# Two-layer trunk mixing bidirectional delta-rule scans and banded attention over 256 tokens

A Trainium2 kernel in Tile, and a series of changes to it. Each change is traced through the code, then its result is given.

The kernel runs `DEPTH` = 2 layers over 256 tokens; in each layer `gemm` streams weights through `wload` and `wsplit` into split F32R products in PSUM, `scan` makes eight passes of a bidirectional chunked recurrence, and `attend` makes eight passes of banded attention. Their results go through `mix_split` into slices 0 to 15 of `MH` and `ML`, which the output gemms read. `run` interleaves Python generators and so fixes the program order; each call ends only when all its generators are exhausted. The framework derives every semaphore from that order and hands a tag's slot to the next tile once the accesses of the earlier tile are done. Per partition the SBUF pools take 13.3 KiB (`cp`), 12 (`wrp`), 16 (`wsp`), 96.4 (`sp`) and 64 (`big`), together 201.7 KiB, each tag counting its largest tile times its `bufs`.

## The inputs

The reference program's inputs, by name, type and shape:

~~~text
x: float32 [1, 256, 2048]
positions: int32 [1, 256]
norm_g: float32 [2, 2048]
w_in: float32 [2, 2048, 6848]
shift_mu: float32 [2, 2, 3264]
w0: float32 [2, 2, 1024]
decay_up: float32 [2, 2, 96, 1024]
a0: float32 [2, 2, 1024]
iclr_up: float32 [2, 2, 96, 1024]
k_k: float32 [2, 1024]
k_a: float32 [2, 1024]
r_k: float32 [2, 16, 64]
lnx_g: float32 [2, 1024]
lnx_b: float32 [2, 1024]
sink: float32 [2, 16]
w_out: float32 [2, 2048, 2048]
final_g: float32 [2048]
~~~

## The kernel

This version passes the check below.

~~~python
from contextlib import ExitStack
import numpy as np
import concourse.bass as bass
import concourse.tile as tile
from concourse import mybir
from concourse._compat import with_exitstack
F32 = mybir.dt.float32
F32R = mybir.dt.float32r
F16 = mybir.dt.float16
U8 = mybir.dt.uint8
I32 = mybir.dt.int32
AF = mybir.ActivationFunctionType
ALU = mybir.AluOpType
AX = mybir.AxisListType
PSUM = bass.MemoryType.PSUM
D = 2048
T = 256
DEPTH = 2
RW = 1024
NKT = D // 128
NP = 8
RANK = 96
NORM_EPS = 1e-6
LNX_EPS = 64e-5
CHUNK = 64
NC = T // CHUNK
DECAY_C = -0.5 * float(np.exp(-0.5))
NEG = -1e30
P_NG, P_MU0, P_MU1, P_KK, P_KA, P_RK, P_LG, P_LB, P_A0 = 0, 16, 42, 68, 76, 84, 92, 100, 108
P_N = 124
NSH = 26
def _layout():
    names = ["ident", "ones", "bones", "bones2", "cen", "trif", "trib", "gmf", "gmb"]
    off = {n: 128 * i for i, n in enumerate(names)}
    n = 128 * len(names)
    off["band"] = n
    n += 512
    off["inv"] = n
    off["sgn"] = n + 1
    n += 2
    off["lvl"] = n
    n += 64 * len(LEVELS)
    off["eye"] = n
    return off, n + 64
MAGIC = 12582912.0
PI_IN = 3.1415925
def split_const(v, bits, n):
    parts = []
    rest = float(v)
    for i in range(n):
        q = 2.0 ** (int(np.floor(np.log2(abs(rest)))) - bits + 1)
        p = np.round(rest / q) * q if i < n - 1 else float(np.float32(rest))
        parts.append(float(p))
        rest -= p
    return parts
LEVELS = [1, 2, 4, 8, 16, 32]
C_OFF, C_N = _layout()
C_KEEP = C_OFF["lvl"]
def make_consts():
    c = np.zeros((128, C_N), np.float32)
    r = np.arange(128)
    blk = (r[:, None] // 64 == r[None, :] // 64).astype(np.float32)
    put = lambda n, v: c.__setitem__((slice(None), slice(C_OFF[n], C_OFF[n] + v.shape[1])), v)
    put("ident", np.eye(128, dtype=np.float32))
    put("ones", np.ones((128, 128), np.float32))
    put("bones", blk)
    put("bones2", 2.0 * blk)
    put("cen", np.eye(128, dtype=np.float32) - blk / 64.0)
    j, t = r[:, None], r[None, :]
    put("trif", (blk * (j <= t) * DECAY_C).astype(np.float32))
    put("trib", (blk * (j >= t) * DECAY_C).astype(np.float32))
    jj, tt = (r % 64)[:, None], np.arange(64)[None, :]
    put("gmf", np.concatenate([jj < tt, jj <= tt], 1).astype(np.float32))
    put("gmb", np.concatenate([jj > tt, jj >= tt], 1).astype(np.float32))
    band = np.zeros((128, 2, 256), np.float32)
    i, k = r[:, None], r[None, :]
    band[:, 0, 128:] = np.where(k <= i, 0.0, NEG)
    band[:, 1, :128] = np.where(k >= i, 0.0, NEG)
    put("band", band.reshape(128, 512))
    import jax.numpy as jnp
    inv = np.asarray(jnp.power(10000.0, -jnp.arange(32, dtype=jnp.float32) / 32))
    c[:, C_OFF["inv"]] = inv[r % 32]
    c[:, C_OFF["sgn"]] = np.where(r % 64 < 32, -1.0, 1.0)
    m = np.zeros((128, len(LEVELS), 2, 32), np.float32)
    row = r % 64
    cols = np.arange(64)
    for li, b in enumerate(LEVELS):
        lo = cols[(cols // b) % 2 == 0]
        up = cols[(cols // b) % 2 == 1]
        m[:, li, 0] = row[:, None] // b == lo[None, :] // b + 1
        m[:, li, 1] = row[:, None] // b == up[None, :] // b - 1
    put("lvl", m.reshape(128, -1))
    put("eye", (row[:, None] == cols[None, :]).astype(np.float32))
    return c
@with_exitstack
def hybrid_trunk_kernel(ctx, tc, xT, wi, wv, wo, par, fing, dup, iup, sink, pos, cst, out):
    nc = tc.nc
    V, A, G, PE, SY = nc.vector, nc.scalar, nc.gpsimd, nc.tensor, nc.sync
    def pool(name, bufs, **kw):
        return ctx.enter_context(tc.tile_pool(name=name, bufs=bufs, **kw))
    cp = pool("cp", 1)
    wrp = pool("wrp", 3)
    wsp = pool("wsp", 2)
    sp = pool("sp", 1)
    big = pool("big", 4)
    dram = pool("dram", 1, space=bass.MemoryType.DRAM)
    ps_main = pool("ps_main", 3, space=PSUM)
    ps_c = pool("ps_c", 1, space=PSUM)
    ps_w = pool("ps_w", 3, space=PSUM)
    def wbank(name):
        return ps_w.tile([128, 512], F32, tag="w", name=name)
    def st(tag, shape, dt=F32, bufs=1):
        return sp.tile([128, *shape], dt, tag=tag, name=tag, bufs=bufs)
    half = (slice(0, 64), slice(64, 128))
    NL = len(LEVELS)
    PR = cp.tile([128, DEPTH, P_N], F32, name="PR")
    C = cp.tile([128, C_KEEP], F32, name="C")
    cc = lambda n, w=128: C[:, C_OFF[n] : C_OFF[n] + w]
    ident, ones, bones, bones2, cen = (cc(n) for n in ("ident", "ones", "bones", "bones2", "cen"))
    tri = (cc("trif"), cc("trib"))
    gm = (cc("gmf"), cc("gmb"))
    band = cc("band", 512)
    def bigt(dt, name):
        return big.tile([128, NKT, T], dt, tag="big", name=name)
    def x_square(ACC, x, k):
        if k == 0:
            A.activation(ACC, x, AF.Square)
        else:
            sq = st("mf", [T])
            A.activation(sq, x, AF.Square)
            V.tensor_tensor(ACC, ACC, sq, op=ALU.add)
    def x_split(XH, XL, x, k, l):
        g = PR[:, l, P_NG + k : P_NG + k + 1]
        A.activation(XH[:, k, :], x, AF.Copy, scale=g)
        V.scalar_tensor_tensor(XL[:, k, :], x, g, XH[:, k, :].bitcast(F32), op0=ALU.mult, op1=ALU.subtract)
    def rms(ACC):
        pr = wbank("pr")
        for b in range(2):
            PE.matmul(pr[:, b : b + 1], ACC[:, b * 128 : (b + 1) * 128], ones[:, 0:1], start=True, stop=True)
        rt = st("rt", [2])
        V.tensor_scalar(rt, pr[:, 0:2], 1.0 / D, NORM_EPS, op0=ALU.mult, op1=ALU.add)
        G.tensor_tensor(rt, rt, mhalf[:, 0:2], op=ALU.pow)
        dg = st("dg", [2, 128])
        pb = wbank("pb")
        for b in range(2):
            V.tensor_scalar(dg[:, b, :], ident, rt[:, b : b + 1], None, op0=ALU.mult)
            PE.matmul(pb[:, b * 128 : (b + 1) * 128], ones, dg[:, b, :], start=True, stop=True)
        rb = st("rb", [T])
        A.activation(rb, pb[:, 0:T], AF.Copy)
        return rt, rb
    def wload(src):
        raw = wrp.tile([128, 1024], F32, tag="raw", name="raw")
        SY.dma_start(out=raw, in_=src)
        return raw
    def wsplit(raw):
        hi = wsp.tile([128, 1024], F32R, tag="hi", name="hi")
        lo = wsp.tile([128, 1024], F32R, tag="lo", name="lo")
        A.activation(hi, raw, AF.Copy)
        V.tensor_tensor(lo, raw, hi.bitcast(F32), op=ALU.subtract)
        return hi, lo
    def gemm(src, rh, rl, evac, first=None):
        pm = ps_main.tile([128, T], F32, tag="m", name="pm")
        for hf in range(2):
            hi, lo = wsplit(first if first is not None and hf == 0 else wload(src[hf]))
            for k in range(8):
                kk = hf * 8 + k
                wh, wl = hi[:, k * 128 : (k + 1) * 128], lo[:, k * 128 : (k + 1) * 128]
                PE.matmul(pm, wh, rh[:, kk, :], start=(kk == 0), stop=False)
                PE.matmul(pm, wh, rl[:, kk, :], start=False, stop=False)
                PE.matmul(pm, wl, rh[:, kk, :], start=False, stop=(kk == 15))
            if hf == 0:
                yield
        evac(pm)
        yield
    first_w = wload(wi[0, 0, 0])
    XH, XL = bigt(F32R, "XH"), bigt(F32R, "XL")
    ACC = st("acc", [T])
    SY.dma_start(out=PR, in_=par.rearrange("l p n -> p l n"))
    xs = []
    for k in range(NKT):
        x = st("x", [T], bufs=3)
        SY.dma_start(out=x, in_=xT[:, k, :])
        x_split(XH, XL, x, k, 0)
        x_square(ACC, x, k)
    SY.dma_start(out=C, in_=cst[:, 0:C_KEEP])
    mhalf = cp.tile([128, 4], F32, name="mhalf")
    V.memset(mhalf, -0.5)
    DP = cp.tile([128, DEPTH, NSH + 8 + 8 + 16], F32, name="DP")
    LV = cp.tile([128, NL, 512], U8, name="LV")
    EYE = cp.tile([128, 64], F16, name="EYE")
    FG = cp.tile([128, NKT], F32, name="FG")
    SK = cp.tile([128, DEPTH * 16], F32, name="SK")
    COS = cp.tile([128, T], F32, name="COS")
    SIN = cp.tile([128, T], F32, name="SIN")
    def setup():
        posi = st("t1", [T], I32, bufs=3)
        SY.dma_start(out=posi, in_=pos.to_broadcast([128, T]))
        SY.dma_start(out=FG, in_=fing)
        SY.dma_start(out=SK, in_=sink.to_broadcast([128, DEPTH * 16]))
        cin = st("LW", [C_N - C_KEEP])
        SY.dma_start(out=cin, in_=cst[:, C_KEEP:C_N])
        for l in range(DEPTH):
            s = DP[:, l, 0:NSH]
            V.tensor_tensor(s, PR[:, l, P_MU0 : P_MU0 + NSH], PR[:, l, P_MU1 : P_MU1 + NSH], op=ALU.add)
            V.tensor_scalar(s, s, -1.0, 1.0, op0=ALU.mult, op1=ALU.add)
            h = DP[:, l, NSH : NSH + 8]
            V.tensor_scalar(h, PR[:, l, P_KA : P_KA + 8], 0.5, None, op0=ALU.mult)
            V.tensor_scalar(DP[:, l, NSH + 8 : NSH + 16], h, -1.0, 1.0, op0=ALU.mult, op1=ALU.add)
            V.tensor_scalar(DP[:, l, NSH + 16 : NSH + 32], PR[:, l, P_A0 : P_A0 + 16], 0.5, None, op0=ALU.mult)
        V.tensor_scalar(SK, SK, 8.0, None, op0=ALU.mult)
        yield
        ang = st("g", [T], bufs=2)
        nn = st("g", [T], bufs=2)
        V.tensor_copy(ang, posi)
        V.tensor_scalar(ang, ang, C[:, C_OFF["inv"] : C_OFF["inv"] + 1], None, op0=ALU.mult)
        def reduce_by(dst, src, period, bits, shift):
            V.tensor_scalar(nn, src, 1.0 / period, shift, op0=ALU.mult, op1=ALU.add)
            V.tensor_scalar(nn, nn, MAGIC, MAGIC, op0=ALU.add, op1=ALU.subtract)
            cur = src
            for p in split_const(period, bits, 4):
                V.scalar_tensor_tensor(dst, nn, -p, cur, op0=ALU.mult, op1=ALU.add)
                cur = dst
        two_pi = 2.0 * np.pi
        reduce_by(ang, ang, two_pi * 4096.0, 7, 0.0)
        for dst, shift, add in ((SIN, 0.0, 0.0), (COS, 0.25, np.pi / 2)):
            reduce_by(dst, ang, two_pi, 11, shift)
            if add:
                V.tensor_scalar(dst, dst, float(add), None, op0=ALU.add)
            V.tensor_scalar(dst, dst, PI_IN, -PI_IN, op0=ALU.min, op1=ALU.max)
            A.activation(dst, dst, AF.Sin)
        V.tensor_scalar(SIN, SIN, C[:, C_OFF["sgn"] : C_OFF["sgn"] + 1], None, op0=ALU.mult)
        yield
        V.tensor_copy(
            LV.rearrange("p l (n x) -> p l n x", x=32),
            cin[:, 0 : 64 * NL].rearrange("p (l s x) -> p l s x", s=2, x=32)[:, :, 0, :].unsqueeze(2).to_broadcast([128, NL, 16, 32]),
        )
        V.tensor_copy(
            LV.rearrange("p l (n x) -> p l n x", x=32)[:, :, 8:16, :],
            cin[:, 0 : 64 * NL].rearrange("p (l s x) -> p l s x", s=2, x=32)[:, :, 1, :].unsqueeze(2).to_broadcast([128, NL, 8, 32]),
        )
        V.tensor_copy(EYE, cin[:, 64 * NL : 64 * NL + 64])
        yield
    def run(*gens):
        gens = [(iter(g), n) for g, n in gens]
        done = [0] * len(gens)
        live = set(range(len(gens)))
        while live:
            i = min(live, key=lambda i: ((done[i] + 1) / gens[i][1], i))
            try:
                next(gens[i][0])
                done[i] += 1
            except StopIteration:
                live.discard(i)
    def chain(*gens):
        for g in gens:
            yield from g
    xin = xT
    prev_tail = (setup(), 3)
    for l in range(DEPTH):
        prm = lambda o, j: PR[:, l, o + j : o + j + 1]
        dpm = lambda o, j: DP[:, l, o + j : o + j + 1]
        rt, rb = rms(ACC)
        MH, ML = bigt(F32R, "MH"), bigt(F32R, "ML")
        ct = [0]
        def inproj(evac, first=None):
            s = wi[l, ct[0]]
            ct[0] += 1
            return gemm(s, XH, XL, evac, first)
        def shift_evac(j, dst):
            def evac(pm):
                u = st("u", [T], bufs=2)
                V.tensor_tensor(u, pm, rb, op=ALU.mult)
                A.activation(dst, u, AF.Identity, scale=dpm(0, j))
                V.scalar_tensor_tensor(dst[:, 1:T], u[:, 0 : T - 1], prm(P_MU0, j), dst[:, 1:T], op0=ALU.mult, op1=ALU.add)
                V.scalar_tensor_tensor(dst[:, 0 : T - 1], u[:, 1:T], prm(P_MU1, j), dst[:, 0 : T - 1], op0=ALU.mult, op1=ALU.add)
            return evac
        def silu_evac(dst):
            def evac(pm):
                g = st("g", [T], bufs=2)
                th = st("g", [T], bufs=2)
                V.tensor_tensor(g, pm, rb, op=ALU.mult)
                A.activation(th, g, AF.Tanh, scale=0.5)
                V.scalar_tensor_tensor(dst, th, 1.0, g, op0=ALU.add, op1=ALU.mult)
            return evac
        def mix_split(j, y, g2):
            mf = st("mf", [T])
            V.scalar_tensor_tensor(mf, y, 0.5, g2, op0=ALU.mult, op1=ALU.mult)
            A.activation(MH[:, j, :], mf, AF.Copy)
            V.tensor_tensor(ML[:, j, :], mf, MH[:, j, :].bitcast(F32), op=ALU.subtract)
        TW = st("TW", [T])
        XA = st("XA", [T])
        xw = st("r", [T], bufs=2)
        run((chain(inproj(shift_evac(24, xw), first_w if l == 0 else None), inproj(shift_evac(25, XA))), 4), prev_tail)
        A.activation(TW[0:RANK, :], xw[0:RANK, :], AF.Tanh)
        V.memset(TW[RANK : RANK + 1, :], 1.0)
        def decays(hf):
            LW = st("LW", [2, 2, 512])
            for d in range(2):
                du = st("th", [512])
                SY.dma_start(out=du[0 : RANK + 1, :], in_=dup[l, d, :, hf * 512 : (hf + 1) * 512])
                for b in range(2):
                    pz = wbank("pz")
                    PE.matmul(pz, TW[0 : RANK + 1, b * 128 : (b + 1) * 128], du[0 : RANK + 1, :], start=True, stop=True)
                    A.activation(LW[:, d, b, :], pz, AF.Tanh, scale=0.5)
                V.tensor_scalar(LW[:, d], LW[:, d], 1.0, None, op0=ALU.add)
            return LW
        LWs = [None, None]
        def pair_gemms(p, t):
            t["k"], t["v"], t["r"], t["gr"] = (st(n, [T], bufs=2) for n in ("k", "v", "r", "gr"))
            iu = t["iu"] = st("iu", [2, 128], bufs=2)
            SY.dma_start(out=iu[0:RANK], in_=iup[l, :, :, p * 128 : (p + 1) * 128].rearrange("d r c -> r d c"))
            yield from inproj(shift_evac(p, t["k"]))
            yield from inproj(shift_evac(8 + p, t["v"]))
            yield from inproj(shift_evac(16 + p, t["r"]))
            yield from inproj(silu_evac(t["gr"]))
        def scan(p, t):
            if p % 4 == 0:
                LWs[0] = decays(p // 4)
            LW = LWs[0]
            K, VV, R, iu = t["k"], t["v"], t["r"], t["iu"]
            dd = lambda x: x.rearrange("p (d x) -> p d x", d=2)
            two = lambda x: x.unsqueeze(1).to_broadcast([128, 2, T])
            c8 = lambda x: x.rearrange("p (n j) -> p n j", j=64)
            sq = st("t1", [T], bufs=3)
            A.activation(sq, K, AF.Square, scale=prm(P_KK, p))
            KR = st("kr", [T])
            A.activation(KR, K, AF.Identity, scale=prm(P_KK, p))
            pk = wbank("pk")
            PE.matmul(pk[:, 0:T], bones2, sq, start=True, stop=True)
            pl = wbank("pl")
            for d in range(2):
                for b in range(2):
                    PE.matmul(pl[:, d * 256 + b * 128 : d * 256 + (b + 1) * 128], LW[:, d, b, (p % 4) * 128 : (p % 4 + 1) * 128], tri[d], start=True, stop=True)
            pa = wbank("pa")
            for d in range(2):
                PE.matmul(pa[:, d * T : (d + 1) * T], iu[0:RANK, d, :], XA[0:RANK, :], start=True, stop=True)
            PP = st("pp", [2, NC, 64])
            IP = st("ip", [2, NC, 64])
            A.activation(PP.rearrange("p d c j -> p (d c j)"), pl, AF.Exp)
            A.activation(IP.rearrange("p d c j -> p (d c j)"), pl, AF.Exp, scale=-1.0)
            TH = st("th", [2 * T])
            for d in range(2):
                A.activation(TH[:, d * T : (d + 1) * T], pa[:, d * T : (d + 1) * T], AF.Tanh, scale=0.5, bias=dpm(NSH + 16, d * 8 + p))
            KD = st("kd", [T])
            V.reciprocal(KD, pk[:, 0:T])
            V.scalar_tensor_tensor(KD, KD, 0.5e24, KR, op0=ALU.min, op1=ALU.mult)
            yield
            MV = st("mv", [2, NC, 2, 64], bufs=2)
            BK = st("bk", [2, NC, 3, 64])
            km = st("km", [2 * T])
            kr4 = KR.rearrange("p (c j) -> p c j", j=64)
            V.scalar_tensor_tensor(MV[:, 0, :, 0, 1:64], PP[:, 0, :, 0:63], -1.0, kr4[:, :, 1:64], op0=ALU.mult, op1=ALU.mult)
            V.scalar_tensor_tensor(MV[:, 1, :, 0, 0:63], PP[:, 1, :, 1:64], -1.0, kr4[:, :, 0:63], op0=ALU.mult, op1=ALU.mult)
            A.activation(MV[:, 0, :, 0, 0:1], kr4[:, :, 0:1], AF.Copy, scale=-1.0)
            A.activation(MV[:, 1, :, 0, 63:64], kr4[:, :, 63:64], AF.Copy, scale=-1.0)
            A.activation(km, TH, AF.Identity, scale=dpm(NSH, p), bias=dpm(NSH + 8, p))
            V.scalar_tensor_tensor(dd(TH), dd(TH), 1.0, two(KD), op0=ALU.add, op1=ALU.mult)
            BK8 = BK.rearrange("p d c s j -> p (d c) s j")
            IP8 = IP.rearrange("p d c j -> p (d c) j")
            V.tensor_tensor(BK8[:, :, 1, :], c8(TH), IP8, op=ALU.mult)
            V.tensor_tensor(dd(km), dd(km), two(K), op=ALU.mult)
            V.tensor_tensor(BK8[:, :, 2, :], c8(km), IP8, op=ALU.mult)
            A.activation(BK8[64:128, :, 0, :], BK8[64:128, :, 2, :], AF.Copy)
            V.tensor_tensor(
                MV[:, :, :, 1, :], R.rearrange("p (c j) -> p c j", j=64).unsqueeze(1).to_broadcast([128, 2, NC, 64]), PP, op=ALU.mult
            )
            PC = st("pc", [2, NC], bufs=2)
            A.activation(PC[:, 0, :], PP[:, 0, :, 63], AF.Copy)
            A.activation(PC[:, 1, :], PP[:, 1, :, 0], AF.Copy)
            yield
            GE = [st(f"ge{h}", [2, NC, 2, 64]) for h in range(2)]
            AT = st("at", [2, NC, 64], F16)
            for d in range(2):
                for h in range(2):
                    pg = wbank("pg")
                    for c in range(NC):
                        PE.matmul(
                            pg[:, c * 128 : (c + 1) * 128],
                            BK[half[h], d, c, 1 - h : 3 - h, :].rearrange("p s j -> p (s j)"),
                            MV[half[h], d, c].rearrange("p s j -> p (s j)"),
                            start=True, stop=True,
                        )
                    V.tensor_tensor(
                        GE[h][:, d].rearrange("p c s j -> p c (s j)"),
                        pg.rearrange("p (c x) -> p c x", c=NC),
                        gm[d].unsqueeze(1).to_broadcast([128, NC, 128]),
                        op=ALU.mult,
                    )
                yield
            for h in range(2):
                A.activation(AT[half[h]].rearrange("p d c j -> p (d c) j"), GE[h][half[h]].rearrange("p d c s j -> p (d c) s j")[:, :, 0, :], AF.Copy)
            SUV = st("suv", [2, NC, 2, 64])
            pv = wbank("pv")
            for b in range(2):
                PE.matmul(pv[:, b * 128 : (b + 1) * 128], VV[:, b * 128 : (b + 1) * 128], cen, start=True, stop=True)
            for h in range(2):
                for q in range(2):
                    dst = SUV[half[1 - h], :, :, h, :].rearrange("p d (b q) j -> p d b q j", q=2)[:, :, :, q, :]
                    src = pv[half[q], 0:T].rearrange("p (b x) -> p b x", b=2)[:, :, h * 64 : h * 64 + 64]
                    for d in range(2):
                        if q:
                            A.activation(dst[:, d], src, AF.Copy)
                        else:
                            V.tensor_copy(dst[:, d], src)
            TV = st("tv", [2, 2, NC * 64], F16)
            V.tensor_copy(TV.rearrange("p s d (c j) -> p (s d c) j", j=64), EYE.unsqueeze(1).to_broadcast([128, 16, 64]))
            yield
            hb = [(d, c, h) for d in range(2) for c in range(NC) for h in range(2)]
            cs = lambda c: slice(c * 64, (c + 1) * 64)
            Tm = lambda d: TV[:, d, d]
            Vm = lambda d: TV[:, 1 - d, d]
            for li, b in enumerate(LEVELS):
                sub = lambda x, o: x.rearrange("p (n two b) -> p n two b", two=2, b=b)[:, :, o, :]
                blk = lambda x: x.rearrange("p (n b) -> p n b", b=b)
                mk = [blk(LV[:, li, s * 256 : (s + 1) * 256]) for s in range(2)]
                pq = wbank("pq")
                for d, c, h in hb:
                    r = half[h]
                    PE.matmul(pq[r, d * T + c * 64 : d * T + (c + 1) * 64], AT[r, d, c, :], Tm(d)[r, cs(c)], start=True, stop=True)
                if li == 0:
                    for d in range(2):
                        m = blk(LV[:, li, d * 256 : d * 256 + 128])
                        V.copy_predicated(sub(Tm(d), d), m, sub(pq[:, d * T : (d + 1) * T], d))
                        m = blk(LV[:, li, (1 - d) * 256 : (1 - d) * 256 + 128])
                        V.copy_predicated(sub(Vm(d), 1 - d), m, sub(AT[:, d].rearrange("p c j -> p (c j)"), 1 - d))
                    yield
                    continue
                Q = st("q16", [2, NC * 64], F16)
                A.activation(Q.rearrange("p d x -> p (d x)"), pq, AF.Copy)
                yield
                pd = wbank("pd")
                for d, c, h in hb:
                    r = half[h]
                    sT, sV = d, 1 - d
                    aT = sT * 256 + d * 128 + c * 32
                    aV = sV * 256 + d * 128 + c * 32
                    PE.matmul(pd[r, aT : aT + 32], Vm(d)[r, cs(c)], sub(Q[r, d, cs(c)], sT), start=True, stop=True)
                    PE.matmul(pd[r, aV : aV + 32], Q[r, d, cs(c)], sub(Vm(d)[r, cs(c)], sV), start=True, stop=True)
                for s in range(2):
                    V.copy_predicated(sub(TV[:, s].rearrange("p d x -> p (d x)"), s), mk[s], blk(pd[:, s * 256 : (s + 1) * 256]))
                yield
            T32 = st("th", [2, NC * 64])
            for d in range(2):
                A.activation(T32[:, d], Tm(d), AF.Copy)
            pf = wbank("pf")
            for d, c, h in hb:
                r = half[h]
                PE.matmul(pf[r, d * T + c * 64 : d * T + (c + 1) * 64], GE[h][r, d, c, 0, :], T32[r, d, cs(c)], start=True, stop=True)
            FN = st("q16", [2, NC * 64], F16)
            V.tensor_tensor(FN.rearrange("p d x -> p (d x)"), pf, T32.rearrange("p d x -> p (d x)"), op=ALU.subtract)
            yield
            pn = wbank("pn")
            for d, c, h in hb:
                r = half[h]
                PE.matmul(pn[r, d * T + c * 64 : d * T + (c + 1) * 64], FN[r, d, cs(c)], Vm(d)[r, cs(c)], start=True, stop=True)
            VF = st("ip", [2, NC * 64])
            for d in range(2):
                V.scalar_tensor_tensor(VF[:, d], Vm(d), 2.0, pn[:, d * T : (d + 1) * T], op0=ALU.mult, op1=ALU.add)
            for h in range(2):
                for d in range(2):
                    c3 = slice(1, 4) if d == 0 else slice(0, 3)
                    A.activation(GE[h][half[h], d, c3, 0, :], MV[half[h], d, c3, 0, :], AF.Copy)
            BT = st("bt", [2, 2, 3, 64])
            order = (list(range(NC)), list(range(NC - 1, -1, -1)))
            for h in range(2):
                pt = wbank("pt")
                for d in range(2):
                    for i in range(3):
                        PE.transpose(
                            pt[:, (d * 3 + i) * 64 : (d * 3 + i + 1) * 64],
                            BK[half[h], d, order[d][i], 1 - h : 3 - h, :].rearrange("p s j -> p (s j)"),
                            ident[half[h], half[h]],
                        )
                A.activation(BT[:, h].rearrange("p d i j -> p (d i j)"), pt[:, 0:384], AF.Copy)
            yield
            py = ps_c.tile([128, NC, 64], F32, tag="y", name="py")
            V.memset(py, 0.0)
            for i in range(NC):
                pc = ps_c.tile([128, 3, 2, 64], F32, tag="c", name="pcc")
                for d in range(2):
                    c = order[d][i]
                    for h in range(2):
                        if i == 0:
                            PE.matmul(pc[half[h], 0, d, :], GE[h][half[1 - h], d, c, 0, :], SUV[half[1 - h], d, c, h, :], start=True, stop=True)
                        else:
                            PE.matmul(pc[half[h], 0, d, :], GE[h][:, d, c, 0, :], SUV[:, d, c, h, :], start=True, stop=True)
                RH = st("rh", [2, 64], bufs=2)
                A.activation(RH, pc[:, 0], AF.Copy)
                yield
                SPt = st("sps", [2, 64], bufs=2)
                if i > 0:
                    for d in range(2):
                        c = order[d][i]
                        for h in range(2):
                            PE.matmul(py[half[h], c, :], MV[half[h], d, c, 1, :], SUV[half[h], d, c, h, :], start=False, stop=False, skip_group_check=True)
                            if i < NC - 1:
                                A.activation(SPt[half[h], d, :], SUV[half[h], d, c, h, :], AF.Copy, scale=PC[half[h], d, c : c + 1])
                for d in range(2):
                    for h in range(2):
                        PE.matmul(pc[half[h], 1, d, :], VF[half[h], d, cs(order[d][i])], RH[half[h], d, :], start=True, stop=True)
                for d in range(2):
                    c = order[d][i]
                    A.activation(SUV[half[0], d, c, 0, :], pc[half[0], 1, d, :], AF.Copy)
                    V.tensor_copy(SUV[half[1], d, c, 1, :], pc[half[1], 1, d, :])
                yield
                if i < NC - 1:
                    for d in range(2):
                        for h in range(2):
                            PE.matmul(pc[half[h], 2, d, :], BT[:, h, d, i, :], SUV[:, d, order[d][i], h, :], start=True, stop=True)
                    for d in range(2):
                        c, cn = order[d][i], order[d][i + 1]
                        for h in range(2):
                            sc = PC[half[h], d, c : c + 1]
                            if i == 0:
                                V.tensor_scalar(SUV[half[h], d, cn, h, :], pc[half[h], 2, d, :], sc, None, op0=ALU.mult)
                            else:
                                V.scalar_tensor_tensor(SUV[half[h], d, cn, h, :], pc[half[h], 2, d, :], sc, SPt[half[h], d, :], op0=ALU.mult, op1=ALU.add)
                for d in range(2):
                    c = order[d][i]
                    for h in range(2):
                        PE.matmul(py[half[h], c, :], GE[h][:, d, c, 1, :], SUV[:, d, c, h, :], start=False, stop=False, skip_group_check=True)
                yield
            ysq = st("t1", [NC, 64], bufs=3)
            A.activation(ysq, py, AF.Square)
            yv = st("yv", [NC])
            V.tensor_reduce(yv, ysq, axis=AX.X, op=ALU.add)
            V.tensor_scalar(yv, yv, 1.0 / 64, LNX_EPS, op0=ALU.mult, op1=ALU.add)
            G.tensor_tensor(yv, yv, mhalf, op=ALU.pow)
            V.tensor_tensor(km[:, 0:T], km[:, 0:T], km[:, T : 2 * T], op=ALU.add)
            V.scalar_tensor_tensor(km[:, 0:T], km[:, 0:T], prm(P_RK, p), R, op0=ALU.mult, op1=ALU.mult)
            pb = wbank("pbn")
            PE.matmul(pb[:, 0:T], bones, km[:, 0:T], start=True, stop=True)
            bv = st("t1", [T], bufs=3)
            V.tensor_tensor(bv, pb[:, 0:T], VV, op=ALU.mult)
            yield
            V.tensor_tensor(ysq, py, yv.unsqueeze(2).to_broadcast([128, NC, 64]), op=ALU.mult)
            pz = wbank("pyt")
            for c in range(NC):
                for h in range(2):
                    PE.matmul(pz[half[h], cs(c)], ysq[half[h], c, :], ident[half[h], half[h]], start=True, stop=True)
            Zt = st("t1", [T], bufs=3)
            A.activation(Zt, pz[:, 0:T], AF.Identity, scale=prm(P_LG, p), bias=prm(P_LB, p))
            V.tensor_tensor(Zt, Zt, bv, op=ALU.add)
            mix_split(p, Zt, t["gr"])
            yield
        NSTEP = 2 + 2 + 1 + 11 + 2 + 12 + 2
        ts = [dict() for _ in range(NP)]
        run((pair_gemms(0, ts[0]), 8))
        for p in range(1, NP):
            run((pair_gemms(p, ts[p]), 8), (scan(p - 1, ts[p - 1]), NSTEP))
        CR = st("cr", [T])
        SR = st("sr", [T])
        KA = st("KA", [2, T])
        VA = st("VA", [2, 256])
        def rope_evac(dst):
            def evac(pm):
                raw = st("u", [T], bufs=2)
                rot = st("rrot", [T])
                A.activation(raw, pm, AF.Copy)
                for q in range(4):
                    SY.dma_start(out=rot[q * 32 : q * 32 + 32, :], in_=raw[(q ^ 1) * 32 : (q ^ 1) * 32 + 32, :])
                V.tensor_tensor(raw, raw, CR, op=ALU.mult)
                V.tensor_tensor(rot, rot, SR, op=ALU.mult)
                V.tensor_tensor(dst, raw, rot, op=ALU.add)
            return evac
        def kv_gemms():
            V.tensor_tensor(CR, COS, rb, op=ALU.mult)
            V.tensor_tensor(SR, SIN, rb, op=ALU.mult)
            for m in range(2):
                yield from inproj(rope_evac(KA[:, m, :]))
            pvs = [ps_main.tile([128, T], F32, tag="m", name="pva") for _ in range(2)]
            for qt in range(4):
                hi, lo = wsplit(wload(wv[l, qt]))
                for k in range(4):
                    kk = qt * 4 + k
                    wh, wl = hi[:, k * 256 : (k + 1) * 256], lo[:, k * 256 : (k + 1) * 256]
                    for b in range(2):
                        tb = slice(b * 128, (b + 1) * 128)
                        PE.matmul(pvs[b], XH[:, kk, tb], wh, start=(kk == 0), stop=False)
                        PE.matmul(pvs[b], XH[:, kk, tb], wl, start=False, stop=False)
                        PE.matmul(pvs[b], XL[:, kk, tb], wh, start=False, stop=(kk == 15))
                yield
            for b in range(2):
                V.tensor_scalar(VA[:, b, :], pvs[b], rt[:, b : b + 1], None, op0=ALU.mult)
        def q_gemms(j, t):
            t["q"] = st("qa", [T], bufs=2)
            t["g"] = st("g2", [T], bufs=2)
            yield from inproj(rope_evac(t["q"]))
            yield from inproj(silu_evac(t["g"]))
        def attend(j, t):
            m, g = divmod(j, 4)
            QA = t["q"]
            po = ps_c.tile([128, T], F32, tag="c", name="po")
            Ss = []
            for h in range(2):
                hd = l * 16 + (2 * m + h) * 4 + g
                ps = wbank("pscr")
                for q in range(2):
                    PE.matmul(ps[:, q * 256 : (q + 1) * 256], QA[half[h], q * 128 : (q + 1) * 128], KA[half[h], m, :], start=True, stop=True)
                S = st("S", [2, 264], bufs=2)
                mx = st("mx", [2], bufs=2)
                A.activation(S[:, :, 256:257], SK[:, hd : hd + 1].unsqueeze(1).to_broadcast([128, 2, 1]), AF.Copy)
                for q in range(2):
                    V.tensor_tensor_reduce(
                        out=S[:, q, 0:256], in0=ps[:, q * 256 : (q + 1) * 256], in1=band[:, q * 256 : (q + 1) * 256],
                        scale=1.0, scalar=-3e38, op0=ALU.add, op1=ALU.max, accum_out=mx[:, q : q + 1],
                    )
                V.tensor_scalar(mx, mx, SK[:, hd : hd + 1], -0.125, op0=ALU.max, op1=ALU.mult)
                den = st("den", [2], bufs=2)
                for q in range(2):
                    A.activation(S[:, q, 0:257], S[:, q, 0:257], AF.Exp, scale=0.125, bias=mx[:, q : q + 1], accum_out=den[:, q : q + 1])
                V.reciprocal(den, den)
                for q in range(2):
                    V.tensor_scalar(S[:, q, 0:256], S[:, q, 0:256], den[:, q : q + 1], None, op0=ALU.mult)
                Ss.append(S)
                yield
            for h in range(2):
                S = Ss[h]
                kv = 2 * m + h
                ppt = wbank("ppt")
                for kb in range(2):
                    for q in range(2):
                        PE.transpose(ppt[:, kb * 256 + q * 128 : kb * 256 + (q + 1) * 128], S[:, q, kb * 128 : (kb + 1) * 128], ident)
                PT = st("PT", [2, 256])
                A.activation(PT.rearrange("p a b -> p (a b)"), ppt, AF.Copy)
                yield
                for kb in range(2):
                    PE.matmul(po[half[h], :], VA[:, kb, kv * 64 : (kv + 1) * 64], PT[:, kb, :], start=(kb == 0), stop=(kb == 1))
            mix_split(8 + j, po, t["g"])
            yield
        tq = [dict() for _ in range(8)]
        run((chain(kv_gemms(), q_gemms(0, tq[0])), 12), (scan(NP - 1, ts[NP - 1]), NSTEP))
        for j in range(1, 8):
            run((q_gemms(j, tq[j]), 4), (attend(j - 1, tq[j - 1]), 5))
        last_layer = l + 1 == DEPTH
        ACC = st("acc", [T])
        if last_layer:
            X2 = bigt(F32, "X2")
        else:
            XH, XL = bigt(F32R, "XH"), bigt(F32R, "XL")
            xd = dram.tile([128, NKT, T], F32, tag="xd", name="xd")
        def out_evac(k):
            xo = st("x", [T], bufs=3)
            SY.dma_start(out=xo, in_=xin[:, k, :])
            def evac(pm):
                x = X2[:, k, :] if last_layer else xo
                V.tensor_tensor(x, pm, xo, op=ALU.add)
                if not last_layer:
                    x_split(XH, XL, x, k, l + 1)
                    SY.dma_start(out=xd[:, k, :], in_=x)
                x_square(ACC, x, k)
                if last_layer:
                    A.activation(x, x, AF.Identity, scale=FG[:, k : k + 1])
            return evac
        early = [gemm(wo[l, k], MH, ML, out_evac(k)) for k in range(3)]
        def heads():
            for g in early:
                next(g)
                yield
        run((heads(), 3), (attend(7, tq[7]), 5))
        run((chain(*early), 3))
        run((chain(*[gemm(wo[l, k], MH, ML, out_evac(k)) for k in range(3, NKT)]), 26))
        prev_tail = (iter(()), 1)
        if not last_layer:
            xin = xd
    rt, rb = rms(ACC)
    for q in range(4):
        for k in range(4 * q, 4 * q + 4):
            e = G if k % 3 == 2 else V
            e.tensor_tensor(X2[:, k, :], X2[:, k, :], rb, op=ALU.mult)
        SY.dma_start(out=out[:, 4 * q : 4 * q + 4, :], in_=X2[:, 4 * q : 4 * q + 4, :])
_KV_HEADS = 4
def _arrays(x, positions, norm_g, w_in, shift_mu, w0, decay_up, a0, iclr_up, k_k, k_a, r_k, lnx_g, lnx_b, sink, w_out, final_g):
    f = lambda a: np.asarray(a)
    x, w_in, w_out, shift_mu = f(x), f(w_in), f(w_out), f(shift_mu)
    L = w_in.shape[0]
    SH = 3 * RW + 2 * RANK
    q0 = SH + RW
    k0 = q0 + RW
    v0 = k0 + 256
    g0 = v0 + 256
    tok = np.arange(128)
    at_cols = []
    for m in range(2):
        for g in range(4):
            at_cols.append(np.concatenate([(8 * m + g) * 64 + np.arange(64), (8 * m + 4 + g) * 64 + np.arange(64)]))
    def tile_of(w, cols):
        t = np.zeros((L, D, 128), w.dtype)
        t[:, :, : len(cols)] = w[:, :, cols]
        return t.reshape(L, 2, 8, 128, 128).transpose(0, 1, 3, 2, 4).reshape(L, 2, 128, 1024)
    tiles = [3 * RW + np.arange(RANK), 3 * RW + RANK + np.arange(RANK)]
    for p in range(NP):
        tiles += [RW + p * 128 + tok, 2 * RW + p * 128 + tok, p * 128 + tok, SH + p * 128 + tok]
    tiles += [k0 + tok, k0 + 128 + tok]
    for j in range(8):
        tiles += [q0 + at_cols[j], g0 + at_cols[j]]
    wi = np.stack([tile_of(w_in, c) for c in tiles], 1)
    wv = w_in[:, :, v0 : v0 + 256].reshape(L, 4, 4, 128, 256).transpose(0, 1, 3, 2, 4).reshape(L, 4, 128, 1024)
    rows = np.concatenate([np.arange(RW)] + [RW + c for c in at_cols])
    wop = w_out[:, rows, :]
    wo = np.stack([tile_of(wop, k * 128 + tok) for k in range(NKT)], 1)
    par = np.zeros((L, 128, P_N), np.float32)
    col = lambda a, n: f(a).reshape(L, n, 128).transpose(0, 2, 1)
    par[:, :, P_NG : P_NG + 16] = col(norm_g, 16)
    for i, o in ((0, P_MU0), (1, P_MU1)):
        mu = shift_mu[:, i]
        par[:, :, o : o + 8] = col(mu[:, RW : 2 * RW], 8)
        par[:, :, o + 8 : o + 16] = col(mu[:, 2 * RW : 3 * RW], 8)
        par[:, :, o + 16 : o + 24] = col(mu[:, :RW], 8)
        par[:, :RANK, o + 24] = mu[:, 3 * RW : 3 * RW + RANK]
        par[:, :RANK, o + 25] = mu[:, 3 * RW + RANK :]
    for a, o in ((k_k, P_KK), (k_a, P_KA), (f(r_k).reshape(L, RW), P_RK), (lnx_g, P_LG), (lnx_b, P_LB)):
        par[:, :, o : o + 8] = col(a, 8)
    for d in range(2):
        par[:, :, P_A0 + 8 * d : P_A0 + 8 * d + 8] = col(f(a0)[:, d], 8)
    dup = np.concatenate([f(decay_up), f(w0)[:, :, None, :]], 2)
    return {
        "xT": x[0].T.reshape(NKT, 128, T).transpose(1, 0, 2),
        "wi": wi,
        "wv": wv,
        "wo": wo,
        "par": par,
        "fing": f(final_g).reshape(NKT, 128).T,
        "dup": dup,
        "iup": f(iclr_up),
        "sink": f(sink).reshape(1, -1),
        "pos": f(positions).reshape(1, T),
        "cst": make_consts(),
    }
def kernel(**inputs):
    import concourse.bacc as bacc
    from concourse.bass_utils import run_bass_kernel_spmd
    arrays = {n: np.ascontiguousarray(a) for n, a in _arrays(**inputs).items()}
    nc = bacc.Bacc("TRN2", target_bir_lowering=False, num_devices=1)
    args = [nc.dram_tensor(n, a.shape, mybir.dt.from_np(a.dtype), kind="ExternalInput").ap() for n, a in arrays.items()]
    out = nc.dram_tensor("out", (128, NKT, T), F32, kind="ExternalOutput").ap()
    with tile.TileContext(nc) as tc:
        hybrid_trunk_kernel(tc, *args, out)
    r = run_bass_kernel_spmd(nc, [arrays], core_ids=[0])
    o = np.asarray(r.results[0]["out"])
    return np.ascontiguousarray(o.transpose(1, 0, 2).reshape(D, T).T).reshape(1, T, D)
~~~

## The check

Each version is built for the chip and then run in the instruction-level simulator with its race detector on. The run must end, and the outputs must be finite and agree with the reference within bounds. A version can fail by a data race (a PSUM bank conflict among them), a semaphore race, a deadlock, NaN or inf, wrong values, a read of memory that it has not written, or a refusal by the build. The simulator fills memory that was never written with NaN and refuses most reads of bytes that still belong to an earlier tile. Tile gives a tile its slot at its first write; tiles of one tag take their slots in the order in which the code first writes them, while other ready work may be reordered; a deadlock over slots is found when the kernel is built.

## Change 1, to the kernel above

~~~diff
--- before.py
+++ after.py
@@ -193,11 +193,11 @@
     COS = cp.tile([128, T], F32, name="COS")
     SIN = cp.tile([128, T], F32, name="SIN")
     def setup():
-        posi = st("t1", [T], I32, bufs=3)
+        posi = st("posi", [T], I32)
         SY.dma_start(out=posi, in_=pos.to_broadcast([128, T]))
         SY.dma_start(out=FG, in_=fing)
         SY.dma_start(out=SK, in_=sink.to_broadcast([128, DEPTH * 16]))
-        cin = st("LW", [C_N - C_KEEP])
+        cin = st("yn", [C_N - C_KEEP])
         SY.dma_start(out=cin, in_=cst[:, C_KEEP:C_N])
         for l in range(DEPTH):
             s = DP[:, l, 0:NSH]
~~~

In setup, the position tile posi moves from the shared tag t1 to a tag of its own, and the constant tile cin moves from tag LW to a new tag yn. Two things are to be checked: whether cin keeps its bytes until the copies into LV and EYE have read them, and whether the pools still fit in SBUF with posi and yn as additional slots.

`cin` is the only tile that the code writes on tag `yn`, and `setup()` is called once, in `prev_tail = (setup(), 3)` ahead of the layer loop. One DMA fills all 448 columns from `C_KEEP` to `C_N`. Two copies read columns 0 to 383 into `LV` and a third reads 384 to 447 into `EYE`, all after the DMA in program order. No second tile asks for the slot, so `cin` keeps its bytes through the last copy.

`posi` takes 256 × 4 B = 1 KiB and `cin` 448 × 4 B = 1.75 KiB. Nothing is given back: `t1` keeps three slots for `sq`, `ysq`, `bv` and `Zt`, and `LW` keeps 8 KiB for the `[2, 2, 512]` tile of `decays`. So `sp` grows from 96.4 to 99.1 KiB.

With `cp` 13.3, `wrp` 12, `wsp` 16 and `big` 64 KiB the sum is 204.4 KiB. The Trainium skill, on its page "SBUF — State Buffer", puts the usable part of a partition at about 208 KiB, so every pool fits.

Verdict: it passes the check.

Result: the version passed the check.

## Change 2, to the kernel above

~~~diff
--- before.py
+++ after.py
@@ -296,7 +296,7 @@
         def decays(hf):
             LW = st("LW", [2, 2, 512])
             for d in range(2):
-                du = st("th", [512])
+                du = st("du", [512])
                 SY.dma_start(out=du[0 : RANK + 1, :], in_=dup[l, d, :, hf * 512 : (hf + 1) * 512])
                 for b in range(2):
                     pz = wbank("pz")
@@ -321,7 +321,7 @@
             dd = lambda x: x.rearrange("p (d x) -> p d x", d=2)
             two = lambda x: x.unsqueeze(1).to_broadcast([128, 2, T])
             c8 = lambda x: x.rearrange("p (n j) -> p n j", j=64)
-            sq = st("t1", [T], bufs=3)
+            sq = st("sq", [T])
             A.activation(sq, K, AF.Square, scale=prm(P_KK, p))
             KR = st("kr", [T])
             A.activation(KR, K, AF.Identity, scale=prm(P_KK, p))
~~~

The tile du in decays leaves tag th and the tile sq in scan leaves tag t1, each for a single-buffer tag of its own. Two things are to be checked: whether the pools fit in SBUF with du and sq added, and whether TH and T32 on th, and ysq, bv and Zt on t1, each get a slot whose earlier tile has had its last read.

`du` is 512 × 4 B = 2 KiB and `sq` is 1 KiB, each with one buffer. `th` stays at 2 KiB for `TH` and `T32`, and `t1` keeps three 1 KiB slots. `sp` goes from 96.4 to 99.4 KiB and the five SBUF pools from 201.7 to 204.7, inside the 208 KiB usable per partition.

On `th`, the last read of `TH` is the product into `BK8[:, :, 1, :]`, in the second step of `scan`; `T32` is first written after the level loop. `T32` is last read by the subtraction into `FN`, before the next scan's `TH`.

On `t1`, each scan now writes `ysq`, `bv` and `Zt`, three tiles for three slots. Their last readers are the `pz` matmuls, the add into `Zt`, and the `mf` product of `mix_split`. All stand in the same scan, and `run` exhausts a scan before the next one starts. `posi` was read in `setup`. On the new tags, the second `du` waits only for the first one's two `pz` matmuls, and `sq` only for the previous `pk` matmul. Every slot is free in time.

Verdict: it passes the check.

Result: the version passed the check.

## Change 3, on top of change 1

~~~diff
--- before.py
+++ after.py
@@ -126,7 +126,7 @@
         if k == 0:
             A.activation(ACC, x, AF.Square)
         else:
-            sq = st("mf", [T])
+            sq = st("xsq", [T])
             A.activation(sq, x, AF.Square)
             V.tensor_tensor(ACC, ACC, sq, op=ALU.add)
     def x_split(XH, XL, x, k, l):
@@ -296,7 +296,7 @@
         def decays(hf):
             LW = st("LW", [2, 2, 512])
             for d in range(2):
-                du = st("th", [512])
+                du = st("du", [512])
                 SY.dma_start(out=du[0 : RANK + 1, :], in_=dup[l, d, :, hf * 512 : (hf + 1) * 512])
                 for b in range(2):
                     pz = wbank("pz")
@@ -321,7 +321,7 @@
             dd = lambda x: x.rearrange("p (d x) -> p d x", d=2)
             two = lambda x: x.unsqueeze(1).to_broadcast([128, 2, T])
             c8 = lambda x: x.rearrange("p (n j) -> p n j", j=64)
-            sq = st("t1", [T], bufs=3)
+            sq = st("sq", [T])
             A.activation(sq, K, AF.Square, scale=prm(P_KK, p))
             KR = st("kr", [T])
             A.activation(KR, K, AF.Identity, scale=prm(P_KK, p))
@@ -439,7 +439,7 @@
                 for s in range(2):
                     V.copy_predicated(sub(TV[:, s].rearrange("p d x -> p (d x)"), s), mk[s], blk(pd[:, s * 256 : (s + 1) * 256]))
                 yield
-            T32 = st("th", [2, NC * 64])
+            T32 = st("t32", [2, NC * 64])
             for d in range(2):
                 A.activation(T32[:, d], Tm(d), AF.Copy)
             pf = wbank("pf")
@@ -453,7 +453,7 @@
             for d, c, h in hb:
                 r = half[h]
                 PE.matmul(pn[r, d * T + c * 64 : d * T + (c + 1) * 64], FN[r, d, cs(c)], Vm(d)[r, cs(c)], start=True, stop=True)
-            VF = st("ip", [2, NC * 64])
+            VF = st("vf", [2, NC * 64])
             for d in range(2):
                 V.scalar_tensor_tensor(VF[:, d], Vm(d), 2.0, pn[:, d * T : (d + 1) * T], op0=ALU.mult, op1=ALU.add)
             for h in range(2):
@@ -520,7 +520,7 @@
                     for h in range(2):
                         PE.matmul(py[half[h], c, :], GE[h][:, d, c, 1, :], SUV[:, d, c, h, :], start=False, stop=False, skip_group_check=True)
                 yield
-            ysq = st("t1", [NC, 64], bufs=3)
+            ysq = st("ysq", [NC, 64])
             A.activation(ysq, py, AF.Square)
             yv = st("yv", [NC])
             V.tensor_reduce(yv, ysq, axis=AX.X, op=ALU.add)
@@ -530,7 +530,7 @@
             V.scalar_tensor_tensor(km[:, 0:T], km[:, 0:T], prm(P_RK, p), R, op0=ALU.mult, op1=ALU.mult)
             pb = wbank("pbn")
             PE.matmul(pb[:, 0:T], bones, km[:, 0:T], start=True, stop=True)
-            bv = st("t1", [T], bufs=3)
+            bv = st("bv", [T])
             V.tensor_tensor(bv, pb[:, 0:T], VV, op=ALU.mult)
             yield
             V.tensor_tensor(ysq, py, yv.unsqueeze(2).to_broadcast([128, NC, 64]), op=ALU.mult)
@@ -538,7 +538,7 @@
             for c in range(NC):
                 for h in range(2):
                     PE.matmul(pz[half[h], cs(c)], ysq[half[h], c, :], ident[half[h], half[h]], start=True, stop=True)
-            Zt = st("t1", [T], bufs=3)
+            Zt = st("zt", [T])
             A.activation(Zt, pz[:, 0:T], AF.Identity, scale=prm(P_LG, p), bias=prm(P_LB, p))
             V.tensor_tensor(Zt, Zt, bv, op=ALU.add)
             mix_split(p, Zt, t["gr"])
@@ -652,14 +652,11 @@
                 if last_layer:
                     A.activation(x, x, AF.Identity, scale=FG[:, k : k + 1])
             return evac
-        early = [gemm(wo[l, k], MH, ML, out_evac(k)) for k in range(3)]
-        def heads():
-            for g in early:
-                next(g)
-                yield
-        run((heads(), 3), (attend(7, tq[7]), 5))
-        run((chain(*early), 3))
-        run((chain(*[gemm(wo[l, k], MH, ML, out_evac(k)) for k in range(3, NKT)]), 26))
+        def outproj(ks):
+            for k in ks:
+                yield from gemm(wo[l, k], MH, ML, out_evac(k))
+        run((outproj(range(2)), 4), (attend(7, tq[7]), 5))
+        run((outproj(range(2, NKT)), 28))
         prev_tail = (iter(()), 1)
         if not last_layer:
             xin = xd
~~~

Eight temporaries get tags of their own, and outproj, which runs each output gemm whole, replaces the early half-gemms of heads beside attend(7). Two things are to be checked: whether every slice of MH and ML that a gemm in outproj reads has been written by mix_split earlier in program order, and whether sp with the added tags fits in SBUF beside the other pools.

`attend(7, tq[7])` calls `mix_split(8 + j, ...)` with index 15 in its fifth step. `run` picks the smallest `(done[i] + 1) / gens[i][1]`: attend at 1/5, `outproj` at 1/4, attend at 2/5, then `outproj` at 2/4 before attend at 3/5. That second `outproj` step is the `hf` = 1 half of a gemm and reads slices 8 to 15, so slice 15 of `MH` is read before its write. This is a fault, but it can show only when the kernel runs, and the build lays out the pools before that.

The version it starts from has `sp` at 99.1 KiB. The new tags add `xsq` 1, `du` 2, `sq` 1, `t32` 2, `vf` 2, `ysq` 1, `bv` 1 and `zt` 1, together 11 KiB. Only `t1` loses its last user and returns 3; `mf`, `th` and `ip` keep theirs. `sp` becomes 107.1 KiB.

`cp`, `wrp`, `wsp` and `sp` then hold 148.4 KiB. Of the 208 KiB in the Trainium skill ("SBUF — State Buffer"), 59.6 remain, and `big` needs 4 × 16 = 64 KiB.

Verdict: the build refuses it.

Result: the version was refused by the build.

~~~text
ValueError: Not enough space for pool "big" with 64 kb per partition, max_allocated=0 in MemoryType.SB. There was 59.40625 kb per partition left
  Pool allocated at kernel.py:100
  line 735, in kernel: hybrid_trunk_kernel(tc, *args, out)
~~~

## Change 4, on top of change 2

~~~diff
--- before.py
+++ after.py
@@ -193,11 +193,11 @@
     COS = cp.tile([128, T], F32, name="COS")
     SIN = cp.tile([128, T], F32, name="SIN")
     def setup():
-        posi = st("t1", [T], I32, bufs=3)
+        posi = st("posi", [T], I32)
         SY.dma_start(out=posi, in_=pos.to_broadcast([128, T]))
         SY.dma_start(out=FG, in_=fing)
         SY.dma_start(out=SK, in_=sink.to_broadcast([128, DEPTH * 16]))
-        cin = st("LW", [C_N - C_KEEP])
+        cin = st("yn", [C_N - C_KEEP])
         SY.dma_start(out=cin, in_=cst[:, C_KEEP:C_N])
         for l in range(DEPTH):
             s = DP[:, l, 0:NSH]
@@ -439,7 +439,7 @@
                 for s in range(2):
                     V.copy_predicated(sub(TV[:, s].rearrange("p d x -> p (d x)"), s), mk[s], blk(pd[:, s * 256 : (s + 1) * 256]))
                 yield
-            T32 = st("th", [2, NC * 64])
+            T32 = st("t32", [2, NC * 64])
             for d in range(2):
                 A.activation(T32[:, d], Tm(d), AF.Copy)
             pf = wbank("pf")
@@ -453,7 +453,7 @@
             for d, c, h in hb:
                 r = half[h]
                 PE.matmul(pn[r, d * T + c * 64 : d * T + (c + 1) * 64], FN[r, d, cs(c)], Vm(d)[r, cs(c)], start=True, stop=True)
-            VF = st("ip", [2, NC * 64])
+            VF = st("vf", [2, NC * 64])
             for d in range(2):
                 V.scalar_tensor_tensor(VF[:, d], Vm(d), 2.0, pn[:, d * T : (d + 1) * T], op0=ALU.mult, op1=ALU.add)
             for h in range(2):
@@ -520,7 +520,7 @@
                     for h in range(2):
                         PE.matmul(py[half[h], c, :], GE[h][:, d, c, 1, :], SUV[:, d, c, h, :], start=False, stop=False, skip_group_check=True)
                 yield
-            ysq = st("t1", [NC, 64], bufs=3)
+            ysq = st("ysq", [NC, 64])
             A.activation(ysq, py, AF.Square)
             yv = st("yv", [NC])
             V.tensor_reduce(yv, ysq, axis=AX.X, op=ALU.add)
@@ -530,7 +530,7 @@
             V.scalar_tensor_tensor(km[:, 0:T], km[:, 0:T], prm(P_RK, p), R, op0=ALU.mult, op1=ALU.mult)
             pb = wbank("pbn")
             PE.matmul(pb[:, 0:T], bones, km[:, 0:T], start=True, stop=True)
-            bv = st("t1", [T], bufs=3)
+            bv = st("bv", [T])
             V.tensor_tensor(bv, pb[:, 0:T], VV, op=ALU.mult)
             yield
             V.tensor_tensor(ysq, py, yv.unsqueeze(2).to_broadcast([128, NC, 64]), op=ALU.mult)
@@ -538,7 +538,7 @@
             for c in range(NC):
                 for h in range(2):
                     PE.matmul(pz[half[h], cs(c)], ysq[half[h], c, :], ident[half[h], half[h]], start=True, stop=True)
-            Zt = st("t1", [T], bufs=3)
+            Zt = st("zt", [T])
             A.activation(Zt, pz[:, 0:T], AF.Identity, scale=prm(P_LG, p), bias=prm(P_LB, p))
             V.tensor_tensor(Zt, Zt, bv, op=ALU.add)
             mix_split(p, Zt, t["gr"])
@@ -652,14 +652,11 @@
                 if last_layer:
                     A.activation(x, x, AF.Identity, scale=FG[:, k : k + 1])
             return evac
-        early = [gemm(wo[l, k], MH, ML, out_evac(k)) for k in range(3)]
-        def heads():
-            for g in early:
-                next(g)
-                yield
-        run((heads(), 3), (attend(7, tq[7]), 5))
-        run((chain(*early), 3))
-        run((chain(*[gemm(wo[l, k], MH, ML, out_evac(k)) for k in range(3, NKT)]), 26))
+        def outproj(ks):
+            for k in ks:
+                yield from gemm(wo[l, k], MH, ML, out_evac(k))
+        run((outproj(range(2)), 4), (attend(7, tq[7]), 5))
+        run((outproj(range(2, NKT)), 28))
         prev_tail = (iter(()), 1)
         if not last_layer:
             xin = xd
~~~

Seven tiles of setup and scan get tags of their own, and outproj, which runs each output gemm whole, replaces the early half-gemms of heads beside attend(7). Two things are to be checked: whether sp with the added tags fits in SBUF beside the other pools, and whether attend(7) has written its slices of MH and ML before any gemm in outproj reads them.

The version it starts from has `sp` at 99.4 KiB, with `du` and `sq` on their own tags. The new tags add `posi` 1, `yn` 1.75, `t32` 2, `vf` 2, `ysq` 1, `bv` 1 and `zt` 1, together 9.75 KiB. `t1` loses its last users and returns 3 KiB. `LW`, `th` and `ip` keep their full size for `LW`, `TH` and `IP`. `sp` becomes 106.1 KiB, and with `cp` 13.3, `wrp` 12 and `wsp` 16 that is 147.4. The Trainium skill ("SBUF — State Buffer") gives about 208 KiB usable, which leaves 60.6. `big`, opened after `sp`, needs four tiles of 16 × 256 × 4 B, or 64 KiB, and does not fit.

`attend(7)` writes slice 15 of `MH` and `ML` in its fifth step. By the ratios in `run` the order is attend 1/5, `outproj` 1/4, attend 2/5, `outproj` 2/4, and that last step reads slices 8 to 15. Slice 15 is therefore read unwritten. This second fault needs a run to appear, while the layout of the pools already fails in the build.

Verdict: the build refuses it.

Result: the version was refused by the build.

~~~text
ValueError: Not enough space for pool "big" with 64 kb per partition, max_allocated=0 in MemoryType.SB. There was 60.40625 kb per partition left
  Pool allocated at kernel.py:100
  line 735, in kernel: hybrid_trunk_kernel(tc, *args, out)
~~~

## Change 5, to the kernel above

~~~diff
--- before.py
+++ after.py
@@ -520,7 +520,7 @@
                     for h in range(2):
                         PE.matmul(py[half[h], c, :], GE[h][:, d, c, 1, :], SUV[:, d, c, h, :], start=False, stop=False, skip_group_check=True)
                 yield
-            ysq = st("t1", [NC, 64], bufs=3)
+            ysq = st("ysq", [NC, 64])
             A.activation(ysq, py, AF.Square)
             yv = st("yv", [NC])
             V.tensor_reduce(yv, ysq, axis=AX.X, op=ALU.add)
@@ -530,7 +530,7 @@
             V.scalar_tensor_tensor(km[:, 0:T], km[:, 0:T], prm(P_RK, p), R, op0=ALU.mult, op1=ALU.mult)
             pb = wbank("pbn")
             PE.matmul(pb[:, 0:T], bones, km[:, 0:T], start=True, stop=True)
-            bv = st("t1", [T], bufs=3)
+            bv = st("bv", [T])
             V.tensor_tensor(bv, pb[:, 0:T], VV, op=ALU.mult)
             yield
             V.tensor_tensor(ysq, py, yv.unsqueeze(2).to_broadcast([128, NC, 64]), op=ALU.mult)
~~~

Near the end of scan, ysq and bv leave the three-buffer tag t1 for single-buffer tags of their own, while posi, sq and Zt stay on t1. Two things are to be checked: whether ysq and bv of one scan are read for the last time before the next scan writes its own, and whether the two added slots fit in SBUF beside the other pools.

`ysq` is written by the `Square` of `py`, read by `V.tensor_reduce`, overwritten by the product of `py` and `yv`, and read last by the `pz` matmuls. `bv` is written from `pb` and `VV` and read once, by `V.tensor_tensor(Zt, Zt, bv, op=ALU.add)`. All of this stands in the last two steps of `scan`. `run` exhausts `scan(p - 1)` before the next `run` call starts `scan(p)`, and the gemms interleaved with it write neither tag. The next `ysq` waits for the earlier `pz` matmuls and the next `bv` for the earlier add; neither of those depends on a later tile of its tag, so one slot each is enough.

Each tile is 256 × 4 B = 1 KiB. `t1` keeps its three slots for `posi`, `sq` and `Zt`, so nothing is returned and `sp` grows by 2 KiB, from 96.4 to 98.4. With `cp` 13.3, `wrp` 12, `wsp` 16 and `big` 64 the SBUF pools take 203.7 KiB. A partition has about 208 KiB usable, so both added slots fit.

Verdict: it passes the check.

Result: the version passed the check.
